# A change to a kernel

A Trainium2 kernel in raw Bass. Each change is traced through the code before it is run; then its result is given, and at the end why.

## The inputs

From the reference program:

~~~python
D_MODEL = 1024
BATCH = 1
SEQ = 256
DEPTH = 2
N_A_LAYERS = DEPTH // 2
N_B_LAYERS = DEPTH - N_A_LAYERS
HG_HEADS = 8
HG_DK = D_MODEL // HG_HEADS
HG_DV = D_MODEL // HG_HEADS
HG_KEY = HG_HEADS * HG_DK
HG_VAL = HG_HEADS * HG_DV
HG_CHUNK = 64
ATT_HEADS = 8
ATT_HD = D_MODEL // ATT_HEADS
ATT_SCALE = ATT_HD ** -0.5
MOBA_BLOCK = 256
MOBA_TOPK = 3
Q_CHUNK = 16
NUM_BUCKETS = 32
MAX_DISTANCE = 1024
N_GROUPS = 4
EXPERTS_PER_GROUP = 8
N_EXPERTS = N_GROUPS * EXPERTS_PER_GROUP
EXPERT_TOPK = 2
EXPERT_FF = D_MODEL // 2
ROW_BLOCK = 128
EPS = 1e-6
kernel_name = 'hgrn2_moba_yoco_hmoe'
_drawn_inputs = setup_inputs
def setup_inputs(seed: int = 0) -> dict:
    key = jax.random.key(seed)
    ks = jax.random.split(key, 24)
    def nrm(k, shape, scale):
        return jax.random.normal(k, shape, jnp.float32) * scale
    res = (2.0 * DEPTH) ** -0.5
    return {
        'x': nrm(ks[0], (BATCH, SEQ, D_MODEL), 1.0),
        'mix_norm': 1.0 + nrm(ks[1], (DEPTH, D_MODEL), 0.05),
        'ffn_norm': 1.0 + nrm(ks[2], (DEPTH, D_MODEL), 0.05),
        'hg_w_in': nrm(ks[3], (N_A_LAYERS, D_MODEL, 2 * HG_KEY + 2 * HG_VAL), D_MODEL ** -0.5),
        'hg_lb': nrm(ks[4], (N_A_LAYERS + 1, HG_KEY), 0.5),
        'hg_o_norm': 1.0 + nrm(ks[5], (N_A_LAYERS, HG_DV), 0.05),
        'hg_w_out': nrm(ks[6], (N_A_LAYERS, HG_VAL, D_MODEL), HG_VAL ** -0.5 * res),
        'kv_norm': 1.0 + nrm(ks[7], (D_MODEL,), 0.05),
        'w_kv': nrm(ks[8], (D_MODEL, 2 * ATT_HEADS * ATT_HD), D_MODEL ** -0.5),
        'k_norm': 1.0 + nrm(ks[9], (ATT_HD,), 0.05),
        'att_w_q': nrm(ks[10], (N_B_LAYERS, D_MODEL, ATT_HEADS * ATT_HD), D_MODEL ** -0.5),
        'q_norm': 1.0 + nrm(ks[11], (N_B_LAYERS, ATT_HD), 0.05),
        'att_w_o': nrm(ks[12], (N_B_LAYERS, ATT_HEADS * ATT_HD, D_MODEL), (ATT_HEADS * ATT_HD) ** -0.5 * res),
        'rel_bias': nrm(ks[13], (NUM_BUCKETS, ATT_HEADS), 0.5),
        'moe_w_group': nrm(ks[14], (DEPTH, D_MODEL, N_GROUPS), D_MODEL ** -0.5),
        'moe_b_group': nrm(ks[15], (DEPTH, N_GROUPS), 0.01),
        'moe_w_expert': nrm(ks[16], (DEPTH, D_MODEL, N_EXPERTS), D_MODEL ** -0.5),
        'moe_b_expert': nrm(ks[17], (DEPTH, N_EXPERTS), 0.01),
        'moe_w_in': nrm(ks[18], (DEPTH, N_EXPERTS, D_MODEL, 2 * EXPERT_FF), D_MODEL ** -0.5),
        'moe_w_out': nrm(ks[19], (DEPTH, N_EXPERTS, EXPERT_FF, D_MODEL), EXPERT_FF ** -0.5 * res),
    }
def setup_inputs(seed=0):
    import zlib
    import numpy as np
    out = dict(_drawn_inputs(seed))
    spreads = {}
    factors = {'kv_norm': 4.582,
     'k_norm': 8.0,
     'q_norm': 5.829,
     'moe_b_group': 6.703,
     'moe_b_expert': 5.332}
    for name, (base, spread) in spreads.items():
        noise = np.random.default_rng([zlib.crc32(name.encode()), seed]).standard_normal(out[name].shape)
        drawn = base * np.exp(spread * noise) if base else spread * noise
        out[name] = __import__('jax').numpy.asarray(drawn.astype(out[name].dtype))
    for name, factor in factors.items():
        out[name] = (out[name] * factor).astype(out[name].dtype)
    return out
~~~

## The kernel

This version passes the check below. Parts that the changes do not touch are left out, as marked.

~~~python
import concourse.bass as bass
from concourse import mybir
from contextlib import ExitStack
FP32 = mybir.dt.float32
I32 = mybir.dt.int32
U8 = mybir.dt.uint8
ALU = mybir.AluOpType
ACT = mybir.ActivationFunctionType
AX = mybir.AxisListType
P = 128
T = 256
TT = T // P
D = 1024
KD = D // P
H = 8
LEVELS = 7
NG, EG = 4, 8
E = NG * EG
FF = 512
KF = FF // P
EPS = 1e-6
QSCALE = float(P) ** -0.5
BLK = 64
CAP = 64
PAIRS = E // 2
RING = 8
UN = 4
ITERS = PAIRS // UN
TURNS = 6 * UN // RING
MIX0, MOE0 = 0, 10
MIX1 = MOE0 + 6 * PAIRS - 2
MOE1 = MIX1 + 8
MOE = [MOE0, MOE1]
NR = 3 * P
XR = 16
(POW_MIX0, _, POW_O, _, POW_FFN0, _, POW_MIX1, _, POW_K, POW_Q, POW_FFN1, _) = range(1, 13)
def build(nc, x, mix_norm, ffn_norm, hg_w_in, hg_lb, hg_o_norm, hg_w_out, kv_norm, w_kv, k_norm,
          att_w_q, q_norm, att_w_o, rel_bias, moe_w_group, moe_b_group, moe_w_expert, moe_b_expert,
          moe_w_in, moe_w_out, c_ident, c_before, c_masks, c_slot, c_prio, c_bucket, c_future, out):
    with ExitStack() as ctx:
        def sb(name, shape, dt=FP32):
            return ctx.enter_context(nc.sbuf_tensor(name, shape, dt))
        def sem(name):
            return ctx.enter_context(nc.semaphore(name))
        ctx.enter_context(nc.allow_non_contiguous_dma(reason="small vectors spread over partitions"))
        ps = ctx.enter_context(nc.psum_tensor("ps", [P, 8, 512], FP32))
        bias_dram = nc.dram_tensor("bias_scratch", (H, P * (NR + 1)), FP32, kind="Internal").ap()
        ring = sb("ring", [P, RING, 4096])
        xs = sb("xs", [P, TT, D])
        ident = sb("ident", [P, P])
        before = sb("before", [P, P])
# ... lines 52 to 61 left out
        br = sb("br", [P, 2, NG + E])
        ms = sb("ms", [P, 18])
        rstd = sb("rstd", [P, 18])
        mhalf = sb("mhalf", [P, 18])
        nmax = sb("nmax", [P, H, 2])
# ... lines 67 to 71 left out
        work = sb("work", [P, 8, 2048])
        def region(i, k=1):
            return work[:, i:i + k, :].rearrange("p r n -> p (r n)")
        hT = region(0).rearrange("p (k t) -> p k t", t=T)
        f_all = region(1)
        ks_all = region(2)
        qp_all = region(3)
        sdiag = region(4).rearrange("p (b t) -> p b t", t=P)
        scross = region(5)[:, 0:1024].rearrange("p (h t) -> p h t", t=P)
        t_odd = region(5)[:, 1024:2048]
        v_all = region(6).rearrange("p (a n) -> p a n", n=D)
        gate = region(7).rearrange("p (a n) -> p a n", n=D)
        xn = region(5).rearrange("p (a n) -> p a n", n=D)
        osq = region(0).rearrange("p (a n) -> p a n", n=D)
        og = region(2).rearrange("p (a n) -> p a n", n=D)
        oT = region(5).rearrange("p (k t) -> p k t", t=T)
        hkvT = hT
        hqT = region(1).rearrange("p (k t) -> p k t", t=T)
        kn = region(2).rearrange("p (a n) -> p a n", n=D)
        qn = region(3).rearrange("p (a n) -> p a n", n=D)
        kT = region(4).rearrange("p (h t) -> p h t", t=T)
        qT = region(5).rearrange("p (h t) -> p h t", t=T)
        bias = region(7).rearrange("p (h s) -> p h s", s=T)
        prob = region(2, 2)[:, 0:H * NR].rearrange("p (h s) -> p h s", s=NR)
        probT = region(0, 2)[:, 0:H * NR].rearrange("p (h s) -> p h s", s=NR)
        hn = region(0).rearrange("p (a n) -> p a n", n=D)
        hrT = region(1).rearrange("p (k t) -> p k t", t=T)
# ... lines 99 to 130 left out
        dv = sem("dve_step")
        ms_ready, rstd_ready = sem("ms_ready"), sem("rstd_ready")
        x_added = sem("residual_added")
        up_part_in, down_part_in = sem("last_up_first_half_in"), sem("last_down_first_half_in")
# ... lines 135 to 138 left out
        f_done, f_exp, k_ready, q_done, q_ready = (sem(n) for n in ("f_done", "f_exp", "k_ready", "q_done", "q_ready"))
        lev_done, upd_ready, pred_done = sem("level_done"), sem("level_operands"), sem("level_scores")
        vg_done, v_ready, g_exp, gate_ready = (sem(n) for n in ("vg_done", "v_ready", "g_exp", "gate_ready"))
        cross_ready = sem("cross_ready")
        o_done, osq_done, og_ready = sem("o_done"), sem("osq_done"), sem("og_ready")
# ... lines 144 to 165 left out
        def chunk(c):
            return ring[:, c % RING, :]
        def in_extra(r, it):
            return is_int(it, 0) and r in (RING, RING + 1)
        def last_pair(it, u):
            return is_int(it, ITERS - 1) and u == UN - 1
        def ring_chunk(layer, r, it):
            return MOE[layer] + r - (0 if is_int(it, 0) and r < RING else 2)
        def gate_or_up(layer, r, it):
            c = extra[r - RING] if in_extra(r, it) else chunk(ring_chunk(layer, r, it))
            return c.rearrange("p (k n) -> p k n", n=512)
        def up_view(c):
            return chunk(c).rearrange("p (k n) -> p k n", n=512)
        def down_view(c):
            return chunk(c).rearrange("p (k n) -> p k n", n=D)
        def over_pairs(eng, body):
            body(0)
            with eng.Fori(1, ITERS - 1) as it:
                body(it)
            body(ITERS - 1)
        def is_int(v, n):
            return type(v) is int and v == n
        block = ctx.enter_context(nc.Block())
        @block.sync
        def _(sp):
# ... lines 191 to 195 left out
            def expert_read(layer, r, it=0):
                q = layer * PAIRS + r // 6
                if r % 6 < 4:
                    return up_done, it * (2 * UN) + (2 * q + 1 + r % 6 // 2)
                return down_done, it * (2 * UN) + (2 * q + 2)
            def read(c):
                if c >= MOE1:
                    return expert_read(1, c - MOE1 + 2)
                if c >= MIX1:
                    return ((kq_done, 2), (kq_done, 4), (kq_done, 6), (kq_done, 8), (av_done, 2), (av_done, 4),
                            (pr_done, 7), (pr_done, 8))[c - MIX1]
                if c >= MOE0:
                    return expert_read(0, c - MOE0 + 2)
                return ((f_done, 2), (f_done, 4), (q_done, 2), (q_done, 4), (vg_done, 2), (vg_done, 4), (vg_done, 6),
                        (vg_done, 8), (pr_done, 3), (pr_done, 4))[c]
            def load(c, dst, src):
                if c >= RING:
                    sp.wait_ge(*read(c - RING))
                sp.dma_start(dst, src).then_inc(loaded[c % RING], 16)
            def load_expert(layer, r, dst, src, it):
                c = ring_chunk(layer, r, it)
                if in_extra(r, it):
                    if layer == 0:
                        sp.wait_ge(o_done, TT)
                        if r == RING:
                            sp.wait_ge(og_ready, 2 * TT)
                    elif r == RING:
                        sp.wait_ge(pv_done, 4)
                        sp.wait_ge(mx_ready, H)
                    else:
                        sp.wait_ge(sc_done, H)
                        sp.wait_ge(pt_done, H)
                    sp.dma_start(dst, src).then_inc(extra_in[r - RING], 16)
                    return
                if is_int(it, 0) and r < RING:
                    sp.wait_ge(*read(c - RING))
# ... lines 232 to 236 left out
            def cols(w, j):
                return w[:, j * 512:(j + 1) * 512].rearrange("(k p) n -> p k n", p=P)
# ... lines 239 to 263 left out
            for j in range(2):
                load(MIX0 + 8 + j, up_view(MIX0 + 8 + j), cols(hg_w_out[0], j))
            def expert_chunk(layer, j, e, copy, c):
                if j < 4:
                    copy(up_view(c), cols(moe_w_in[layer, e], j // 2))
                else:
                    copy(down_view(c), moe_w_out[layer, e].rearrange("(k p) n -> p k n", p=P))
            def experts(layer):
                def load_next(r, it):
                    if in_extra(r, it):
                        load_expert(layer, r, gate_or_up(layer, r, it), cols(moe_w_in[layer, 2 + r % 2], 1), it)
                    else:
                        expert_chunk(layer, r % 6, it * (2 * UN) + (2 * (r // 6) + r % 2),
                                     lambda dst, src: load_expert(layer, r, dst, src, it), ring_chunk(layer, r, it))
                def body(it):
                    order = list(range(6 * UN))
                    if is_int(it, 0):
                        order = order[0:6] + [9, 8] + order[6:8] + order[10:]
                    if is_int(it, ITERS - 1):
                        order = order[:-4]
                    for r in order:
                        load_next(r, it)
                    if is_int(it, ITERS - 1):
                        load_last(it)
# ... lines 288 to 307 left out
            def over(layer):
# ... lines 309 to 311 left out
                with sp.If(n > 1):
                    sp.wait_ge(down_done, 2 * (layer + 1) * PAIRS)
                    with sp.Fori(1, n) as b:
                        with sp.Fori(0, PAIRS) as q:
                            sp.wait_ge(s["x"], b * PAIRS + q - (PAIRS - 1))
                            for j in range(6):
                                expert_chunk(layer, j, q * 2 + j % 2,
                                             lambda dst, src: sp.dma_start(dst, src).then_inc(s["w"], 16), j)
                    sp.wait_ge(s["end"], 1)
            experts(0)
# ... lines 322 to 333 left out
        def _(pool):
            pool.memset(ones[:], 1.0).then_inc(setup, 1)
            pool.memset(mhalf[:], -0.5).then_inc(setup, 1)
            pool.wait_ge(setup, 2)
            def root(i, c0, c1):
                pool.wait_ge(ms_ready, i)
                pool.tensor_tensor(rstd[:, c0:c1], ms[:, c0:c1], mhalf[:, c0:c1], ALU.pow).then_inc(rstd_ready, 1)
            def roots(i, n):
                for a in range(TT):
                    root(i + a, a * n, (a + 1) * n)
            pool.memset(region(4), 0.0).then_inc(setup, 1)
            roots(POW_MIX0, 1)
            pool.wait_ge(rb_ready, 1)
            pool.dma_start(bias_dram.rearrange("h (p n) -> h p n", p=P)[:, :, 0:NR],
                           brow.unsqueeze(1).to_broadcast([H, P, NR])).then_inc(biasout, 16)
            roots(POW_O, H)
            roots(POW_FFN0, 1)
            pool.wait_ge(biasout, 16)
            pool.wait_ge(up_done, 4)
            pool.dma_start(bias, bass.AP(bias_dram.tensor, P - 1, [[NR, P], [P * (NR + 1), H], [1, T]])).then_inc(biasload, 16)
            for a in range(TT):
                root(POW_MIX1 + a, XR + a, XR + a + 1)
            root(POW_K, 0, TT * H)
            root(POW_Q, 0, TT * H)
            roots(POW_FFN1, 1)
        @block.scalar
        def _(act):
            def transposed(n, a, bank, dsts):
                act.wait_ge(nt_done, 2 * n + 2)
                ts = slice(a * P, (a + 1) * P)
                for dst, w in dsts:
                    src = ps[:, bank + 1, :].rearrange("p (k t) -> p k t", t=P)
                    for j in range(4):
                        i = act.activation(dst[:, 4 + j, ts], src[:, j, :], ACT.Copy, scale=wcol[:, w, 4 + j:5 + j])
                    i.then_inc(hT_act, 1)
# ... lines 369 to 376 left out
            for hp in range(4):
                act.wait_ge(q_done, hp + 1)
                act.activation(qp_all[:, hp * 512:(hp + 1) * 512], ps[:, 4 + hp, :], ACT.Copy,
                               scale=QSCALE).then_inc(q_ready, 1)
            act.wait_ge(biasout, 16)
            for i in range(4):
                act.wait_ge(vg_done, i + 1)
                act.activation(gate[:, i % 2, (i // 2) * 512:(i // 2 + 1) * 512], ps[:, 4 + i, :], ACT.Exp,
                               scale=-1.0).then_inc(g_exp, 1)
            for i in range(4):
                act.wait_ge(vg_done, 5 + i)
                act.copy(v_all[:, i % 2, (i // 2) * 512:(i // 2 + 1) * 512], ps[:, 4 + i, :]).then_inc(v_ready, 1)
            act.wait_ge(lev_done, 9)
            act.wait_ge(upd_ready, 8)
            act.copy(scross, ps[:, 0:2, :].rearrange("p b (h t) -> p (b h) t", t=P)).then_inc(cross_ready, 1)
            for a in range(TT):
                act.wait_ge(o_done, a + 1)
                act.activation(osq[:, a, :], ps[:, 4 + 2 * a:6 + 2 * a, :].rearrange("p b n -> p (b n)"),
                               ACT.Square).then_inc(osq_done, 1)
            def oT_tile(n, a, dst):
                for b in range(2):
                    act.wait_ge(ot_done, 2 * n + b + 1)
                    act.copy(dst[:, 4 * b:4 * b + 4, a * P:(a + 1) * P],
                             ps[:, 2 * a + b, :].rearrange("p (k t) -> p k t", t=P)).then_inc(oT_ready, 1)
            for a in range(TT):
                oT_tile(a, a, oT)
            def weighted_columns(layer, buf, half, bank):
                for k in range(4):
                    i = act.activation(xgT[:, buf, 4 * half + k, :], ps[:, bank, k * P:(k + 1) * P], ACT.Copy,
                                       scale=wcol[:, 3 + layer, 4 * half + k:4 * half + k + 1])
                return i
            def over(layer):
# ... lines 409 to 411 left out
                with act.If(n > 1):
                    with act.Fori(1, n) as b:
                        with act.Fori(0, PAIRS) as q:
# ... lines 415 to 417 left out
                            weighted_columns(layer, 0, 1, 5)
                            act.copy(spread, ps[:, 0, 0:T]).then_inc(s["xg"], 1)
                            act.wait_ge(s["up"], v)
                            act.activation(en, ps[:, 6, :], ACT.Exp, scale=-1.0).then_inc(s["exp"], 1)
                            act.wait_ge(s["y"], v)
                            act.copy(y, ps[:, 6:8, :].rearrange("p b n -> p (b n)")).then_inc(s["ye"], 1)
                    act.wait_ge(s["end"], 1)
            def moe(layer):
# ... lines 426 to 432 left out
                def gathered(it, u, half):
                    q = P0 + u
                    act.wait_ge(gat_done, it * (2 * UN) + (2 * q + half + 1))
                    if not (type(it) is int and it * UN + q < 2):
                        act.wait_ge(up_done, it * (2 * UN) + 2 * (q - 1))
                    bank = 7 if is_int(it, 0) and u == 0 and half else 4
                    weighted_columns(layer, u % 2, half, bank).then_inc(xg_ready, 1)
                def body(it):
                    for u in range(UN):
# ... lines 442 to 450 left out
                        for half in range(2):
                            act.wait_ge(down_done, it * (2 * UN) + (2 * q + 1 + half))
                            if not (type(it) is int and it * UN + q < 1):
                                act.wait_ge(c_done, it * (2 * UN) + 2 * q)
                            act.copy(y[:, half * 512:(half + 1) * 512], ps[:, 6 + half, :]).then_inc(y_ready, 1)
                gathered(0, 0, 0)
                gathered(0, 0, 1)
# ... lines 458 to 462 left out
            for i in range(8):
# ... lines 464 to 466 left out
                if i < TT:
                    act.wait_ge(rstd_ready, POW_MIX1 + a)
                act.activation(dst[:, a, half * 512:(half + 1) * 512], ps[:, (i // 4) * 4 + 2 * a + half, :],
                               ACT.Square, scale=rstd[:, XR + a:XR + a + 1]).then_inc(sq_done, 1)
            def heads_T(i0, dst, w):
                for b in range(4):
                    act.wait_ge(tkq_done, i0 + b + 1)
                    act.activation(dst[:, 2 * b:2 * b + 2, :], ps[:, i0 + b, :].rearrange("p (k t) -> p k t", t=T),
                                   ACT.Copy, scale=kqcol[:, w:w + 1]).then_inc(kqT_ready, 1)
            def att_v(i):
                act.wait_ge(av_done, i + 1)
                act.activation(v_all[:, i % 2, (i // 2) * 512:(i // 2 + 1) * 512], ps[:, i, :], ACT.Copy,
                               scale=rstd[:, XR + i % 2:XR + i % 2 + 1]).then_inc(av_ready, 1)
            def head_exp(h):
                act.wait_ge(mx_ready, h + 1)
                act.activation(prob[:, h, 0:P], prob[:, h, 0:P], ACT.Exp, bias=nmax[:, h, 0:1],
                               accum_out=esum[:, h, 0:1])
                act.activation(prob[:, h, P:NR], prob[:, h, P:NR], ACT.Exp, bias=nmax[:, h, 1:2],
                               accum_out=esum[:, h, 1:2]).then_inc(ex_done, 1)
            def prob_T(h):
                act.wait_ge(pt_done, h + 1)
                act.copy(probT[:, h, :], ps[:, 4 + h % 4, 0:NR]).then_inc(pT_ready, 1)
            def heads_o(b):
                act.wait_ge(pv_done, b + 1)
                act.copy(oT[:, 2 * b:2 * b + 2, :], ps[:, b, :].rearrange("p (k t) -> p k t", t=T))\
                   .then_inc(oT_ready, 1)
            heads_T(0, kT, 0)
# ... lines 494 to 505 left out
            prob_T(6)
            prob_T(7)
            for b in range(1, 4):
                heads_o(b)
            moe(1)
        @block.vector
        def _(dve):
            steps = [0]
            def link(ins):
                steps[0] += 1
                ins.then_inc(dv, 1)
                dve.wait_ge(dv, steps[0])
            def rms(i, c0, c1, width, meanwhile=lambda: None):
                dve.tensor_scalar(ms[:, c0:c1], ms[:, c0:c1], 1.0 / width, EPS, ALU.mult, ALU.add)\
                   .then_inc(ms_ready, 1)
                meanwhile()
                dve.wait_ge(rstd_ready, i)
            def transposed(n, a, bank, dsts):
                dve.wait_ge(nt_done, 2 * n + 1)
                ts = slice(a * P, (a + 1) * P)
                for dst, w in dsts:
                    src = ps[:, bank, :].rearrange("p (k t) -> p k t", t=P)
                    dve.tensor_tensor(dst[:, 0:4, ts], src, wcol[:, w, 0:4].unsqueeze(2).to_broadcast([P, 4, P]),
                                      ALU.mult).then_inc(hT_dve, 1)
            def norm(i, dst, a, meanwhile=lambda: None):
                link(dve.tensor_tensor_reduce(out=dst[:, a, :], in0=xs[:, a, :], in1=xs[:, a, :], scale=1.0,
                                              scalar=0.0, op0=ALU.mult, op1=ALU.add, accum_out=ms[:, a:a + 1]))
                rms(i + a, a, a + 1, D, meanwhile)
                dve.tensor_scalar(dst[:, a, :], xs[:, a, :], rstd[:, a:a + 1], None, ALU.mult).then_inc(xn_ready, 1)
            def add_projection(n, a, half):
                dve.wait_ge(pr_done, 4 * n + 2 * a + half + 1)
                dst = xs[:, a, half * 512:(half + 1) * 512]
                dve.tensor_tensor(dst, dst, ps[:, 4 + 2 * a + half, :], ALU.add).then_inc(x_added, 1)
                dve.wait_ge(x_added, 4 * n + 2 * a + half + 1)
            def projected_and_normed(n, i):
                add_projection(n, 0, 0)
                add_projection(n, 0, 1)
                norm(i, hn, 0)
                transposed((2, 6)[n], 0, 0, [(hrT, 3 + n)])
                add_projection(n, 1, 0)
                add_projection(n, 1, 1)
                norm(i, hn, 1, lambda: transposed((2, 6)[n] + 1, 1, 2, [(hrT, 3 + n)]))
            for a in range(TT):
                dve.wait_ge(x_in, 16 * TT)
                norm(POW_MIX0, xn, a)
            dve.wait_ge(w_in, SMALL)
            link(dve.tensor_tensor(lbw[:, 4, :], lbl[:, 0, :], lbl[:, 1, :], ALU.max))
# ... lines 553 to 575 left out
            def level(l):
                dve.wait_ge(lev_done, l + 1)
                m = 1 << l >> 1
                if l == 0:
                    dve.tensor_tensor(qp_all, qp_all, f_all, ALU.mult).then_inc(upd_ready, 1)
                else:
                    t_now, t_next = (f_all, t_odd) if l % 2 else (t_odd, f_all)
# ... lines 583 to 588 left out
                    dve.tensor_tensor(kv[:, :, 0, :], kv[:, :, 0, :],
                                      tv[:, :, 1].unsqueeze(2).to_broadcast([P, nb, m]), ALU.mult)\
                       .then_inc(upd_ready, 1)
                    if l < LEVELS:
                        link(dve.tensor_tensor(t_next[:, 0:nb], tv[:, :, 0], tv[:, :, 1], ALU.mult))
                dve.copy_predicated(sdiag, masks[:, l:l + 1, :].to_broadcast([P, 2 * H, P]),
                                    ps[:, 0:4, :].rearrange("p b (h t) -> p (b h) t", t=P)).then_inc(pred_done, 1)
                dve.wait_ge(upd_ready, l + 1)
                dve.wait_ge(pred_done, l + 1)
            def silu_gate(i):
                gv = gate[:, i % 2, (i // 2) * 512:(i // 2 + 1) * 512]
                dve.wait_ge(g_exp, i + 1)
                link(dve.tensor_scalar(gv, gv, 1.0, None, ALU.add))
                link(dve.reciprocal(gv, gv))
                link(dve.tensor_tensor(gv, ps[:, 4 + i, :], gv, ALU.mult))
                g3 = gv.rearrange("p (h n) -> p h n", n=P)
                dve.tensor_tensor(g3, g3, onorm[:, :].unsqueeze(1).to_broadcast([P, 4, P]), ALU.mult)\
                   .then_inc(gate_ready, 1)
            dve.wait_ge(masks_ld, 16)
            link(dve.tensor_copy(masks[:], masks_in))
            dve.wait_ge(late_in, LATE)
            link(dve.tensor_scalar(kqcol[:, 2:3], kqcol[:, 1:2], QSCALE, None, ALU.mult))
            dve.wait_ge(setup, 3)
            dve.wait_ge(q_ready, 4)
            dve.wait_ge(k_ready, 4)
            for l in range(LEVELS + 1):
                level(l)
                if l < 4:
                    silu_gate(l)
            dve.wait_ge(gate_ready, 4)
            for a in range(TT):
                dve.wait_ge(osq_done, a + 1)
                link(dve.tensor_reduce(ms[:, a * H:(a + 1) * H], osq[:, a, :].rearrange("p (h n) -> p h n", n=P),
                                       AX.X, ALU.add))
                rms(POW_O + a, a * H, (a + 1) * H, P)
                for h in range(H):
                    i = dve.scalar_tensor_tensor(og[:, a, h * P:(h + 1) * P],
                                                 ps[:, 4 + 2 * a + h // 4, (h % 4) * P:(h % 4 + 1) * P],
                                                 rstd[:, a * H + h:a * H + h + 1], gate[:, a, h * P:(h + 1) * P],
                                                 ALU.mult, ALU.mult)
                    if h % 4 == 3:
                        i.then_inc(og_ready, 1)
            projected_and_normed(0, POW_FFN0)
            def router(layer):
                dve.wait_ge(rt_done, layer + 1)
                for a in range(TT):
                    i = dve.scalar_tensor_tensor(lg[:, a, :], ps[:, 4, a * (NG + E):(a + 1) * (NG + E)],
                                                 rstd[:, a:a + 1], br[:, layer, :], ALU.mult, ALU.add)
                link(i)
                def b(v, n):
                    return v.unsqueeze(2).to_broadcast([P, TT, n])
                def one_hot(dst, tmp, v, mx, n):
                    link(dve.tensor_reduce(mx, v, AX.X, ALU.max))
                    link(dve.tensor_tensor(tmp, v, b(mx, n), ALU.is_equal))
                    link(dve.tensor_tensor(tmp, tmp, prio[:, 0:n].unsqueeze(1).to_broadcast([P, TT, n]), ALU.mult))
                    link(dve.tensor_reduce(ss, tmp, AX.X, ALU.max))
                    link(dve.tensor_tensor(dst, tmp, b(ss, n), ALU.is_equal))
                one_hot(goh, gpr, lg[:, :, 0:NG], gmx, NG)
                dve.tensor_tensor(gpr, lg[:, :, 0:NG], b(gmx, NG), ALU.subtract).then_inc(gl_ready, 1)
                link(dve.tensor_tensor(tmp32, lg[:, :, NG:].rearrange("p a (g e) -> p a g e", g=NG),
                                       goh.unsqueeze(3).to_broadcast([P, TT, NG, EG]), ALU.mult))
                link(dve.tensor_reduce(es, tmp32.rearrange("p a g e -> p a e g"), AX.X, ALU.add))
                one_hot(oh1, pr8, es, m1, EG)
                link(dve.scalar_tensor_tensor(es2, oh1, -3e38, es, ALU.mult, ALU.add))
                one_hot(oh2, pr8, es2, m2, EG)
                dve.tensor_tensor(dd, m2, m1, ALU.subtract).then_inc(el_ready, 1)
                link(dve.tensor_tensor(a8, oh1, oh2, ALU.add))
                dve.tensor_tensor(asg.rearrange("p a (g e) -> p a g e", g=NG), goh.unsqueeze(3)
                                  .to_broadcast([P, TT, NG, EG]), a8.unsqueeze(2).to_broadcast([P, TT, NG, EG]),
                                  ALU.mult).then_inc(asg_ready, 1)
                dve.wait_ge(gl_exp, layer + 1)
                link(dve.tensor_reduce(gsm, gex, AX.X, ALU.add))
                dve.wait_ge(el_exp, layer + 1)
                link(dve.tensor_scalar(w1, e2, 1.0, None, ALU.add))
                link(dve.tensor_tensor(w1, w1, gsm, ALU.mult))
                link(dve.reciprocal(w1, w1))
                link(dve.tensor_tensor(w2, w1, e2, ALU.mult))
                link(dve.tensor_tensor(oh1, oh1, b(w1, EG), ALU.mult))
                link(dve.tensor_tensor(oh2, oh2, b(w2, EG), ALU.mult))
                link(dve.tensor_tensor(wt8, oh1, oh2, ALU.add))
                link(dve.tensor_tensor(tmp32, goh.unsqueeze(3).to_broadcast([P, TT, NG, EG]),
                                       wt8.unsqueeze(2).to_broadcast([P, TT, NG, EG]), ALU.mult))
                t3 = tmp32.rearrange("p a g e -> p a (g e)")
                for a in range(TT):
                    i = dve.tensor_copy(wgt[:, :, a, :], t3[:, a, :].rearrange("p (q e) -> p q e", e=2))
                dve.wait_ge(pos_done, layer + 1)
                link(dve.scalar_tensor_tensor(tpos, ps[:, 5, 0:TT * E].rearrange("p (a e) -> p a e", e=E), 1.0, asg,
                                              ALU.add, ALU.mult))
                for a in range(TT):
                    i = dve.tensor_scalar(pos[:, :, a, :], tpos[:, a, :].rearrange("p (q e) -> p q e", e=2), -1.0,
                                          None, ALU.add)
                link(i)
            def passes(layer):
                dve.wait_ge(count_done, layer + 1)
                link(dve.tensor_reduce(cmx, ps[:, 6, 0:E], AX.X, ALU.max))
                for j in range(1, 4):
                    i = dve.tensor_scalar(nblf[:, j:j + 1], cmx, float(j * CAP), None, ALU.is_gt)
                link(i)
                link(dve.tensor_reduce(nblf[:, 0:1], nblf[:, 1:4], AX.X, ALU.add))
                dve.tensor_scalar(nblk[:, layer:layer + 1], nblf[:, 0:1], 1.0, None, ALU.add).then_inc(nblk_ready, 1)
# ... lines 689 to 722 left out
            def build_pick(q, signal):
                ins = dve.tensor_tensor(pick, pos[:, q].unsqueeze(3).to_broadcast([P, TT, 2, BLK]),
                                        slot[:, :].unsqueeze(1).unsqueeze(1).to_broadcast([P, TT, 2, BLK]),
                                        ALU.is_equal)
                ins.then_inc(signal, 1)
# ... lines 728 to 747 left out
                def spread_out(it, u):
                    q = P0 + u
                    dve.wait_ge(st_done, it * UN + (q + 1))
                    if not (type(it) is int and it * UN + q < 1):
                        dve.wait_ge(c_done, it * (2 * UN) + 2 * q)
                    dve.tensor_copy(spread, ps[:, 5, 0:T]).then_inc(s_ready, 1)
                def pick_for(it, u):
                    q = P0 + u
                    if not (type(it) is int and it * UN + q < 1):
                        dve.wait_ge(gat_done, it * (2 * UN) + 2 * q)
                        dve.wait_ge(pickw_ready, it * UN + q)
                    build_pick(it * UN + u, pick_ready)
                def weigh(it, u):
                    q = P0 + u
                    dve.wait_ge(pick_ready, it * UN + (q + 1))
                    if not (type(it) is int and it * UN + q < 1):
                        dve.wait_ge(st_done, it * UN + q)
                    dve.tensor_tensor(pickw, pick, wgt[:, it * UN + u].unsqueeze(3).to_broadcast([P, TT, 2, BLK]),
                                      ALU.mult).then_inc(pickw_ready, 1)
                pick_for(0, 0)
                passes(layer)
                def body(it):
                    for u in range(UN):
                        last = last_pair(it, u)
                        weigh(it, u)
                        if not last:
                            pick_for(it, u + 1)
                        silu(it, u)
                        spread_out(it, u)
# ... lines 777 to 833 left out
        def _(pe):
            def mm(o, l, r, start=True, stop=True):
                return pe.matmul(o, l, r, start=start, stop=stop)
            def tr(o, i):
                return pe.transpose(o, i, ident[:])
            def arrived(c, it=0):
                pe.wait_ge(loaded[c % RING], it * (16 * TURNS) + 16 * (c // RING + 1))
            def transposes(n, a, bank, src):
                for k in range(KD):
                    i = tr(ps[:, bank + k // 4, (k % 4) * P:(k % 4 + 1) * P], src[:, a, k * P:(k + 1) * P])
                    if k % 4 == 3:
                        i.then_inc(nt_done, 1)
            def hT_ready(n):
                pe.wait_ge(hT_dve, n)
                pe.wait_ge(hT_act, n)
            def project(c, lhs, bank, a, signal):
                arrived(c)
                for k in range(KD):
                    i = mm(ps[:, bank, :], lhs[:, k, a * P:(a + 1) * P], up_view(c)[:, k, :], k == 0, k == KD - 1)
                i.then_inc(signal, 1)
            pe.wait_ge(c_in, 16)
# ... lines 855 to 858 left out
            for j, (signal, bank0) in enumerate(((f_done, 0), (q_done, 4))):
                for hp in range(4):
# ... lines 861 to 867 left out
                    for h in (2 * hp, 2 * hp + 1):
                        for k in range(KD):
                            i = mm(ps[:, bank0 + hp, (h % 2) * T:(h % 2 + 1) * T],
                                   up_view(c)[:, k, (h % 4) * P:(h % 4 + 1) * P], hT[:, k, :], k == 0, k == KD - 1)
                    i.then_inc(signal, 1)
                if j == 0:
                    pe.wait_ge(rb_in, 16 * 3)
                    mm(ps[0:H, 7, 0:NR], rbw, bucket).then_inc(rb_done, 1)
            q3 = qp_all.rearrange("p (h t) -> p h t", t=T)
            k3 = ks_all.rearrange("p (h t) -> p h t", t=T)
            pe.wait_ge(k_ready, 4)
            pe.wait_ge(q_ready, 4)
            for l in range(LEVELS + 1):
                if l:
                    pe.wait_ge(upd_ready, l)
                    pe.wait_ge(pred_done, l)
                for h in range(H):
                    for a in range(TT):
                        b = 2 * h + a
                        i = mm(ps[:, b // 4, (b % 4) * P:(b % 4 + 1) * P], k3[:, h, a * P:(a + 1) * P],
                               q3[:, h, a * P:(a + 1) * P])
                i.then_inc(lev_done, 1)
                if l >= 4:
                    pe.wait_ge(gate_ready, l - 3)
                project(MIX0 + 4 + l // 2, hT, 4 + l % 4, l % 2, vg_done)
            pe.wait_ge(upd_ready, LEVELS + 1)
            pe.wait_ge(pred_done, LEVELS + 1)
            for h in range(H):
                i = mm(ps[:, h // 4, (h % 4) * P:(h % 4 + 1) * P], k3[:, h, 0:P], q3[:, h, P:T])
            i.then_inc(lev_done, 1)
            pe.wait_ge(v_ready, 4)
            for a in range(TT):
                if a:
                    pe.wait_ge(cross_ready, 1)
                for h in range(H):
                    o = ps[:, 4 + 2 * a + h // 4, (h % 4) * P:(h % 4 + 1) * P]
                    if a:
                        mm(o, scross[:, h, :], v_all[:, 0, h * P:(h + 1) * P], True, False)
                    i = mm(o, sdiag[:, 2 * h + a, :], v_all[:, a, h * P:(h + 1) * P], a == 0, True)
                i.then_inc(o_done, 1)
            def out_and_router(layer, n, c, lhs):
                for i in range(4):
                    a, half = i // 2, i % 2
                    if layer == 0 and half == 0:
                        if a:
                            pe.wait_ge(oT_ready, 2)
                        for k in range(KD):
                            if k % 4 == 0:
                                pe.wait_ge(og_ready, 2 * a + k // 4 + 1)
                            j = tr(ps[:, 2 * a + k // 4, (k % 4) * P:(k % 4 + 1) * P], og[:, a, k * P:(k + 1) * P])
                            if k % 4 == 3:
                                j.then_inc(ot_done, 1)
                        pe.wait_ge(oT_ready, 2 * a + 2)
                    project(c + half, lhs, 4 + i, a, pr_done)
                    if i == 2:
                        pe.wait_ge(x_added, 4 * layer + 2)
                        transposes(n, 0, 0, xs)
                router(layer, 0)
                pe.wait_ge(x_added, 4 * layer + 4)
                transposes(n + 1, 1, 2, xs)
                router(layer, 1)
            def router(layer, a):
                for k in range(KD):
                    if k == 0:
                        pe.wait_ge(hT_dve, (3, 9)[layer] + a)
                    if k == KD // 2:
                        pe.wait_ge(hT_act, (3, 9)[layer] + a)
                    i = mm(ps[:, 4, a * (NG + E):(a + 1) * (NG + E)], hrT[:, k, a * P:(a + 1) * P],
                           wr[:, layer, k, :], k == 0, k == KD - 1)
                if a == TT - 1:
                    i.then_inc(rt_done, 1)
            out_and_router(0, 2, MIX0 + 8, oT)
            def gather(q, bank, half, signal):
                for k in range(4):
                    for a in range(TT):
                        i = mm(ps[:, bank, k * P:(k + 1) * P], hn[:, a, (4 * half + k) * P:(4 * half + k + 1) * P],
                               pick[:, a].rearrange("p e s -> p (e s)"), a == 0, a == TT - 1)
                if signal is not None:
                    i.then_inc(signal, 1)
                return i
            def up(weights, bank, buf, signal, ks=range(KD)):
                for k in ks:
                    for x2 in range(2):
                        rows = slice(x2 * BLK, (x2 + 1) * BLK)
                        i = mm(ps[rows, bank, :], xgT[:, buf, k, rows], weights[x2][:, k, :], k == 0, k == KD - 1)
                if signal is not None:
                    i.then_inc(signal, 1)
            def hidden_T(bank, signal):
                for k in range(KF):
                    i = tr(ps[:, bank, k * P:(k + 1) * P], hid[:, k * P:(k + 1) * P])
                i.then_inc(signal, 1)
            def down(c, half, signal):
                for k in range(KF):
                    for x2 in range(2):
                        rows = slice(x2 * BLK, (x2 + 1) * BLK)
                        i = mm(ps[rows, 6 + half, :], hidT[:, k, rows],
                               down_view(c + x2)[:, k, half * 512:(half + 1) * 512], k == 0, k == KF - 1)
                if signal is not None:
                    i.then_inc(signal, 1)
            def spread_T(bank, signal):
                for a in range(TT):
                    i = tr(ps[:, bank, a * P:(a + 1) * P], pickw[:, a].rearrange("p e s -> p (e s)"))
                if signal is not None:
                    i.then_inc(signal, 1)
# ... lines 972 to 999 left out
            def moe(layer):
                pe.wait_ge(asg_ready, layer + 1)
                mm(ps[:, 5, 0:E], before[:], asg[:, 0, :])
                mm(ps[:, 5, E:2 * E], ones[:], asg[:, 0, :], True, False)
                mm(ps[:, 5, E:2 * E], before[:], asg[:, 1, :], False, True).then_inc(pos_done, 1)
                mm(ps[:, 6, 0:E], ones[:], asg[:, 0, :], True, False)
                mm(ps[:, 6, 0:E], ones[:], asg[:, 1, :], False, True).then_inc(count_done, 1)
                P0 = layer * PAIRS
                def gather_next(it, u, half):
                    q = P0 + u
                    if half == 0:
                        pe.wait_ge(pick_ready, it * UN + (q + 1))
                    if not (type(it) is int and it * UN + q < 1 and half == 0):
                        pe.wait_ge(xg_ready, it * (2 * UN) + (2 * q + half))
                    gather(None, 4, half, gat_done)
# ... lines 1015 to 1094 left out
            def heads_transposes(src, bank0, n0):
                for a in range(TT):
                    pe.wait_ge(kqn_ready, n0 + a + 1)
                    if a == 0:
                        pe.wait_ge(kqn_ready, n0 + 2)
                    for h in range(H):
                        i = tr(ps[:, bank0 + h // 2, (h % 2) * T + a * P:(h % 2) * T + (a + 1) * P],
                               src[:, a, h * P:(h + 1) * P])
                        if a and h % 2:
                            i.then_inc(tkq_done, 1)
            def att_v(i):
                pe.wait_ge(kqT_ready, i + 1)
                project(MIX1 + 4 + i // 2, hkvT, i, i % 2, av_done)
            def scores(h):
                if h >= 4:
                    pe.wait_ge(mx_ready, h - 3)
                bank = 4 + h % 4
                mm(ps[:, bank, 0:P], qT[:, h, 0:P], kT[:, h, 0:P])
                mm(ps[:, bank, P:NR], qT[:, h, P:T], kT[:, h, :]).then_inc(sc_done, 1)
            def probs_T(h):
                pe.wait_ge(pn_ready, h + 1)
                if h < 4:
                    pe.wait_ge(mx_ready, h + 5)
                else:
                    pe.wait_ge(pT_ready, h - 3)
                for j in range(3):
                    i = tr(ps[:, 4 + h % 4, j * P:(j + 1) * P], prob[:, h, j * P:(j + 1) * P])
                i.then_inc(pt_done, 1)
            def probs_v(b):
                pe.wait_ge(pT_ready, 2 * b + 2)
                for h in (2 * b, 2 * b + 1):
                    o = (h % 2) * T
                    mm(ps[:, b, o:o + T], v_all[:, 0, h * P:(h + 1) * P], probT[:, h, 0:T], True, False)
                    i = mm(ps[:, b, o + P:o + T], v_all[:, 1, h * P:(h + 1) * P], probT[:, h, T:NR], False, True)
                i.then_inc(pv_done, 1)
# ... lines 1130 to 1151 left out
SMALL = 16 * 2
LATE = 16 * 18
_INS = ['x', 'mix_norm', 'ffn_norm', 'hg_w_in', 'hg_lb', 'hg_o_norm', 'hg_w_out', 'kv_norm', 'w_kv', 'k_norm',
# ... lines 1155 to 1181 left out
def kernel(**inputs):
# ... lines 1183 to 1187 left out
    def give(name, a):
        arrays[name] = a
        args.append(nc.dram_tensor(name, a.shape, mybir.dt.from_np(a.dtype), kind="ExternalInput").ap())
# ... lines 1191 to 1194 left out
    args.append(nc.dram_tensor("out_0", (1, T, D), FP32, kind="ExternalOutput").ap())
# ... lines 1196 to 1199 left out
~~~

## The check

Each version is built for the chip and then run in the instruction-level simulator with its race detector on. The run must end, and the outputs must be finite and agree with the reference within bounds. A version can fail by a data race, a semaphore race, a deadlock, NaN or inf, wrong values, a read of memory that it has not written, or a refusal by the build. The simulator fills memory that was never written with NaN and refuses most reads of bytes that still belong to an earlier tile.

## Change 1, to the kernel above

~~~diff
--- before.py
+++ after.py
@@ -33,7 +33,7 @@
 MOE = [MOE0, MOE1]
 NR = 3 * P
 XR = 16
-(POW_MIX0, _, POW_O, _, POW_FFN0, _, POW_MIX1, _, POW_K, POW_Q, POW_FFN1, _) = range(1, 13)
+(POW_MIX0, _, POW_O, _, _, _, POW_FFN0, _, POW_MIX1, _, POW_K, POW_Q, POW_FFN1, _) = range(1, 15)
 def build(nc, x, mix_norm, ffn_norm, hg_w_in, hg_lb, hg_o_norm, hg_w_out, kv_norm, w_kv, k_norm,
           att_w_q, q_norm, att_w_o, rel_bias, moe_w_group, moe_b_group, moe_w_expert, moe_b_expert,
           moe_w_in, moe_w_out, c_ident, c_before, c_masks, c_slot, c_prio, c_bucket, c_future, out):
@@ -83,7 +83,7 @@
         gate = region(7).rearrange("p (a n) -> p a n", n=D)
         xn = region(5).rearrange("p (a n) -> p a n", n=D)
         osq = region(0).rearrange("p (a n) -> p a n", n=D)
-        og = region(2).rearrange("p (a n) -> p a n", n=D)
+        og = region(1).rearrange("p (a n) -> p a n", n=D)
         oT = region(5).rearrange("p (k t) -> p k t", t=T)
         hkvT = hT
         hqT = region(1).rearrange("p (k t) -> p k t", t=T)
@@ -216,7 +216,7 @@
                 c = ring_chunk(layer, r, it)
                 if in_extra(r, it):
                     if layer == 0:
-                        sp.wait_ge(o_done, TT)
+                        sp.wait_ge(o_done, 4)
                         if r == RING:
                             sp.wait_ge(og_ready, 2 * TT)
                     elif r == RING:
@@ -346,7 +346,8 @@
             pool.wait_ge(rb_ready, 1)
             pool.dma_start(bias_dram.rearrange("h (p n) -> h p n", p=P)[:, :, 0:NR],
                            brow.unsqueeze(1).to_broadcast([H, P, NR])).then_inc(biasout, 16)
-            roots(POW_O, H)
+            for g in range(4):
+                root(POW_O + g, 4 * g, 4 * g + 4)
             roots(POW_FFN0, 1)
             pool.wait_ge(biasout, 16)
             pool.wait_ge(up_done, 4)
@@ -386,12 +387,13 @@
             for i in range(4):
                 act.wait_ge(vg_done, 5 + i)
                 act.copy(v_all[:, i % 2, (i // 2) * 512:(i // 2 + 1) * 512], ps[:, 4 + i, :]).then_inc(v_ready, 1)
-            act.wait_ge(lev_done, 9)
-            act.wait_ge(upd_ready, 8)
-            act.copy(scross, ps[:, 0:2, :].rearrange("p b (h t) -> p (b h) t", t=P)).then_inc(cross_ready, 1)
-            for a in range(TT):
-                act.wait_ge(o_done, a + 1)
-                act.activation(osq[:, a, :], ps[:, 4 + 2 * a:6 + 2 * a, :].rearrange("p b n -> p (b n)"),
+            for g in range(4):
+                if g == 2:
+                    act.wait_ge(lev_done, 9)
+                    act.wait_ge(upd_ready, 8)
+                    act.copy(scross, ps[:, 0:2, :].rearrange("p b (h t) -> p (b h) t", t=P)).then_inc(cross_ready, 1)
+                act.wait_ge(o_done, g + 1)
+                act.activation(osq[:, g // 2, (g % 2) * 512:(g % 2 + 1) * 512], ps[:, 4 + g, :],
                                ACT.Square).then_inc(osq_done, 1)
             def oT_tile(n, a, dst):
                 for b in range(2):
@@ -515,9 +517,11 @@
                 steps[0] += 1
                 ins.then_inc(dv, 1)
                 dve.wait_ge(dv, steps[0])
-            def rms(i, c0, c1, width, meanwhile=lambda: None):
+            def mean_ready(c0, c1, width):
                 dve.tensor_scalar(ms[:, c0:c1], ms[:, c0:c1], 1.0 / width, EPS, ALU.mult, ALU.add)\
                    .then_inc(ms_ready, 1)
+            def rms(i, c0, c1, width, meanwhile=lambda: None):
+                mean_ready(c0, c1, width)
                 meanwhile()
                 dve.wait_ge(rstd_ready, i)
             def transposed(n, a, bank, dsts):
@@ -616,18 +620,22 @@
                 if l < 4:
                     silu_gate(l)
             dve.wait_ge(gate_ready, 4)
-            for a in range(TT):
-                dve.wait_ge(osq_done, a + 1)
-                link(dve.tensor_reduce(ms[:, a * H:(a + 1) * H], osq[:, a, :].rearrange("p (h n) -> p h n", n=P),
-                                       AX.X, ALU.add))
-                rms(POW_O + a, a * H, (a + 1) * H, P)
-                for h in range(H):
-                    i = dve.scalar_tensor_tensor(og[:, a, h * P:(h + 1) * P],
-                                                 ps[:, 4 + 2 * a + h // 4, (h % 4) * P:(h % 4 + 1) * P],
-                                                 rstd[:, a * H + h:a * H + h + 1], gate[:, a, h * P:(h + 1) * P],
-                                                 ALU.mult, ALU.mult)
-                    if h % 4 == 3:
-                        i.then_inc(og_ready, 1)
+            def o_squares(g):
+                dve.wait_ge(osq_done, g + 1)
+                link(dve.tensor_reduce(ms[:, 4 * g:4 * g + 4], osq[:, g // 2, (g % 2) * 512:(g % 2 + 1) * 512]
+                                       .rearrange("p (h n) -> p h n", n=P), AX.X, ALU.add))
+                mean_ready(4 * g, 4 * g + 4, P)
+            for a in range(TT):
+                o_squares(2 * a)
+                o_squares(2 * a + 1)
+                for g in (2 * a, 2 * a + 1):
+                    dve.wait_ge(rstd_ready, POW_O + g)
+                    for j in range(4):
+                        h = 4 * (g % 2) + j
+                        i = dve.scalar_tensor_tensor(og[:, a, h * P:(h + 1) * P], ps[:, 4 + g, j * P:(j + 1) * P],
+                                                     rstd[:, 4 * g + j:4 * g + j + 1], gate[:, a, h * P:(h + 1) * P],
+                                                     ALU.mult, ALU.mult)
+                    i.then_inc(og_ready, 1)
             projected_and_normed(0, POW_FFN0)
             def router(layer):
                 dve.wait_ge(rt_done, layer + 1)
@@ -892,19 +900,20 @@
                 project(MIX0 + 4 + l // 2, hT, 4 + l % 4, l % 2, vg_done)
             pe.wait_ge(upd_ready, LEVELS + 1)
             pe.wait_ge(pred_done, LEVELS + 1)
-            for h in range(H):
-                i = mm(ps[:, h // 4, (h % 4) * P:(h % 4 + 1) * P], k3[:, h, 0:P], q3[:, h, P:T])
-            i.then_inc(lev_done, 1)
             pe.wait_ge(v_ready, 4)
             for a in range(TT):
                 if a:
+                    for h in range(H):
+                        i = mm(ps[:, h // 4, (h % 4) * P:(h % 4 + 1) * P], k3[:, h, 0:P], q3[:, h, P:T])
+                    i.then_inc(lev_done, 1)
                     pe.wait_ge(cross_ready, 1)
                 for h in range(H):
                     o = ps[:, 4 + 2 * a + h // 4, (h % 4) * P:(h % 4 + 1) * P]
                     if a:
                         mm(o, scross[:, h, :], v_all[:, 0, h * P:(h + 1) * P], True, False)
                     i = mm(o, sdiag[:, 2 * h + a, :], v_all[:, a, h * P:(h + 1) * P], a == 0, True)
-                i.then_inc(o_done, 1)
+                    if h % 4 == 3:
+                        i.then_inc(o_done, 1)
             def out_and_router(layer, n, c, lhs):
                 for i in range(4):
                     a, half = i // 2, i % 2
~~~

### Trace

1. The diff, in order.
- Constants: the pow indices run to 14, with four for POW_O.
- `og`: region(2) to region(1).
- `load_expert`, layer 0: `o_done` threshold TT becomes 4.
- Pool: four roots of 4 columns replace two of 8.
- ACT: the scross copy moves behind two square steps; squares go one bank each, with 4 `osq_done`.
- DVE: `mean_ready` is split out of `rms`; `o_squares` and the `og` loop work in groups of four heads.
- PE: the cross product (banks 0-1, `lev_done` 9) moves after the a=0 outputs; `o_done` rises once per bank, banks 4-7.

2. Constants. The left side has 14 names for `range(1, 15)`: MIX0 1-2, O 3-6, FFN0 7-8, MIX1 9-10, K 11, Q 12, FFN1 13-14. Pool's calls give 2+4+2+2+1+1+2 = 14 increments of `rstd_ready`, in that order. DVE raises `ms_ready` in two MIX0 norms (1, 2), four `mean_ready` calls (3-6) and two FFN0 norms (7, 8). ACT's `POW_MIX1 + a` follows symbolically. The later DVE norms are left out but the printed names serve both sides. Counts agree.

3. Can `og` in region 1 destroy live f data? Region 1 is `f_all`, read by DVE as `t_now` at odd levels, the last being l=7. Level 7 closes with `dve.wait_ge(upd_ready, l + 1)` at 8, and the first `og` write follows on the same FIFO engine, after further linked reductions. The q update of that level is in left-out lines of the same body, ahead of the final kv update. PE's operands are `k3` in region 2 and `q3` in region 3, not f. Those reads close.

4. Does `hrT`, also region 1, overwrite `og` before PE transposes it? This overlap is new. At i=0 PE transposes `og[:, 0]`; at i=2 it waits `og_ready` 3 and 4 and transposes `og[:, 1]`, then projects, and only then runs `transposes(n, 0, 0, xs)`, raising `nt_done` to 5 and 6. DVE writes `hrT` after `nt_done` ≥ 5 and ACT after ≥ 6. The Trainium skill's tensor engine page states that matmuls start and complete in program order, so both increments mean every `og` read has finished. The second tile comes later still.

5. Why region 2 had to be left: DVE may write `og` tile 0 at `osq_done` 2, while PE is still reading `k3` for the cross product. With `og` in region 1 that write misses `ks_all`. `qp_all` is untouched too.

6. PE, ACT and DVE by hand. PE waits `upd_ready` 8, `pred_done` 8, `v_ready` 4. Heads 0-3 go to bank 4, `o_done` 1; heads 4-7 to bank 5, `o_done` 2. Cross: eight matmuls to banks 0-1, `lev_done` 9, then a wait for `cross_ready` 1. ACT: `o_done` 1, square bank 4; `o_done` 2, square bank 5; then `lev_done` 9 and `upd_ready` 8, copy to scross. Is there a cycle? ACT's first two squares need only a=0 outputs that precede the cross product on PE, and PE's cross needs nothing from ACT beyond `v_ready`. PE then fills bank 6 (`o_done` 3) and bank 7 (`o_done` 4), and ACT squares each. No cycle.

7. Bank sharing. Bank 4: PE finishes, ACT squares, DVE reads only after `osq_done` 2. While DVE reads 4 and 5, ACT is on banks 0-1 or 6-7 and PE writes 0-1 or 6-7. ACT touches 6 only at `o_done` 3, when PE is on 7. Banks 0-1 were last read by DVE's `copy_predicated`, closed by `pred_done` 8. PE's `og` transposes reuse banks 0-1 after `cross_ready` 1, so the copy is over. Projection i=0 writes bank 4 after `oT_ready` 2, which follows `ot_done` 2 and hence `og_ready` 2, after both DVE groups. Bank 5 has the same line. Banks 6 and 7 follow `oT_ready` 4, behind `og_ready` 4. Banks 2-3 take tile 1's transposes after `pred_done` 8. No two engines meet in a bank.

8. Accumulation flags. At a=0 every product starts and stops alone. At a=1 each head's scross product has start=True, directly followed by its sdiag product with start=False. A later head's start clears bits in the bank, but the earlier head's pair is already finished. The sums survive.

9. Overlays touched by the new timing. `osq` is region 0, over `hT`: the last `hT` projection (l=7) precedes `o_done` 1 on PE. `scross` is the first half of region 5, `t_odd` the second half: disjoint. `oT` covers region 5, but ACT writes it after waiting `o_done` 4, when PE has read all of scross. `hn` over `osq` is written by DVE after its own reductions and after `pr_done`.

10. Statistics. Group g reduces to `ms[:, 4g:4g+4]` under `link`, then scales it in place. While Pool reads columns 0:4, DVE writes 4:8; disjoint. Two Pool roots can now be queued together. Could `rstd_ready` 3 be met by the wrong one? Both increments come from one engine, whose queue the Trainium skill's PSUM page calls strict FIFO, and each instruction completes when all eight cores are done. Each `og` group waits `POW_O + g`, then reads `rstd` column 4g+j = 8a+h, its own head. Same-index partitions also keep Pool free of cross-core reads. FFN0 rewrites column 0 of `ms` and `rstd` only after the `og` reads, behind `pr_done`.

11. Extra expert buffers. Their placement is left out. r=9 waits `o_done` 4, which now marks the last PE read of `k3`, `q3`, `sdiag`, `scross` and `v_all`; r=8 adds `og_ready` 4, with two increments per tile as before, covering `gate`. A buffer guarded by `o_done` alone could not already have held region 1, since `hrT` is written there afterwards. All printed waits on `o_done` and `osq_done` carry the new counts.

12. Legality. The bank-wide ACT square reads 512 fp32 from one bank to SBUF; the `og` op has one PSUM tensor input; Pool touches SBUF only. `rms` calls `mean_ready`, defined just above it.

13. Weighing. No step leaves an open fault. The riskiest new access is `hrT` over `og` in region 1, closed by `dve.wait_ge(nt_done, 2 * n + 1)` and ACT's counterpart, since PE issues those transposes after the last `og` read. The forecast is that the version ends with correct values; the remaining doubt lies in left-out views and waits.

Verdict before the run: it passes the check (chance of passing: 89 in 100).

### Result

The version passed the check.

## Why change 1 passed

A near version failed with a data race:

~~~text
RaceCondition: Single-core race (core 0)
WRITE(work) without proper synchronization with prior op READ(work) which is PE instruction #346, but this WRITE is only synchronized with PE instructions through #345.
Prior Instruction I-3590 :  PE Matmult out=[dt.float32@ps_set:[[4096, 128], [1, 128]]] in=[dt.float32@work_set+6272:[[16384, 128], [1, 128]], dt.float32@work_set+4096:[[16384, 128], [1, 128]]] start_tensor_calc=True stop_tensor_calc=True tile_size=(128, 128) tile_position=(0, 0) 
[cut]
~~~

From that version to this one:

~~~diff
--- before.py
+++ after.py
@@ -84,5 +84,5 @@
         xn = region(5).rearrange("p (a n) -> p a n", n=D)
         osq = region(0).rearrange("p (a n) -> p a n", n=D)
-        og = region(2).rearrange("p (a n) -> p a n", n=D)
+        og = region(1).rearrange("p (a n) -> p a n", n=D)
         oT = region(5).rearrange("p (k t) -> p k t", t=T)
         hkvT = hT
~~~

The easiest place to break is the reuse of region 2. The change lets ACT square banks 4 and 5 at `o_done` 1 and 2, so DVE can write `og` tile 0 after `osq_done` 2 and `rstd_ready` at `POW_O`. PE may then still be running the eight cross products, now issued after `o_done` 2, which read `k3[:, h, 0:P]` in region 2. No wait orders that write behind `lev_done` 9. What keeps this right is `og = region(1)`: the write misses `k3` and `q3`, and `f_all` there is dead after level 7.

The near version kept `og = region(2)`. Its message names PE reads at `work_set+4096` and `work_set+6272`. These are 2·2048, the start of `k3`, and 3·2048+128, `q3[:, 0, P:T]`: the first cross product. The unsynchronized WRITE, whose instruction is cut, is likely the first `og` operation. It was ordered only through #345, likely the last a=0 output.

Before the change, one `o_done` rose per tile after all cross products, and that protected region 2. The deciding rule is in the message: a write must be synchronized with the earlier read.

The new overlay, `hrT` over `og`, is closed by the `nt_done` waits of `transposed`, because PE issues those transposes after the last `og` read and, by the Trainium skill's tensor engine page, completes matmuls in order.

The trace in hindsight. The forecast was right. Step 5 decided it: it named the move out of region 2 and the exact reads of `k3` that the near version's message reports. Step 4 closed the new overlay that the move creates. The recount agrees: 14 pow indices, `o_done` 4, `og_ready` 4, `nt_done` 5 and 6, `rstd` column 4g+j. Step 11 rested on left-out lines for the placement of the extra buffers, and step 3 on left-out lines for the q update. The pass settles both doubts for the simulator only; a chip run is not run.

To carry over. When products are moved behind a signal that starts a later stage, list the operands those products still read and check that nothing released by the earlier signal writes the same region; then check the last readers and next writers of the region the buffer moves to.
